# A change to a kernel

A Trainium2 kernel in Tile. Each change is traced through the code before it is run; then its result is given, and at the end why.

## The inputs

From the reference program:

~~~python
D_MODEL = 1024
BATCH = 1
SEQ = 1024
DEPTH = 1
HEAD_DIM = D_MODEL // 16
GLA_HEADS = 4
GLA_DK = HEAD_DIM // 2
GLA_DV = HEAD_DIM
GLA_GATE_RANK = 16
GLA_GATE_TAU = 16.0
GLA_CHUNK = 64
CONV_CH = 4 * HEAD_DIM
CONV_GROUPS = 4
CONV_WIDTH = 31
DIFF_HEADS = 4
DIFF_D = HEAD_DIM
Q_BLOCK = 128
D_MIX = GLA_HEADS * GLA_DV + CONV_CH + DIFF_HEADS * 2 * DIFF_D
IN_SPLITS = (GLA_HEADS * GLA_DK, GLA_HEADS * GLA_DK, GLA_HEADS * GLA_DV, GLA_GATE_RANK,
             GLA_HEADS * GLA_DV, 2 * CONV_CH, DIFF_HEADS * 2 * DIFF_D,
             DIFF_HEADS * 2 * DIFF_D, DIFF_HEADS * 2 * DIFF_D)
N_IN = sum(IN_SPLITS)
N_GROUPS = 4
EXPERTS_PER_GROUP = 4
N_EXPERTS = N_GROUPS * EXPERTS_PER_GROUP
TOP_K = 2
D_EXPERT = D_MODEL // 4
EPS = 1e-6
kernel_name = 'hymba_style_hybrid_gla_conv_diffattn_hmoe'
_drawn_inputs = setup_inputs
def setup_inputs(seed: int = 0) -> dict:
    key = jax.random.key(seed)
    ks = jax.random.split(key, 32)
    L, D, f32 = DEPTH, D_MODEL, jnp.float32
    def nrm(k, shape, scale):
        return jax.random.normal(k, shape, f32) * scale
    def gain(k, shape):
        return 1.0 + 0.02 * jax.random.normal(k, shape, f32)
    return {
        'x': nrm(ks[0], (BATCH, SEQ, D), 1.0),
        'mix_norm_g': gain(ks[1], (L, D)),
        'w_in': nrm(ks[2], (L, D, N_IN), D ** -0.5),
        'gla_gate_w': nrm(ks[3], (L, GLA_GATE_RANK, GLA_HEADS * GLA_DK), GLA_GATE_RANK ** -0.5),
        'gla_gate_b': nrm(ks[4], (L, GLA_HEADS * GLA_DK), 0.1),
        'gla_norm_g': gain(ks[5], (L, GLA_DV)),
        'conv_w': nrm(ks[6], (L, CONV_WIDTH, CONV_CH), CONV_WIDTH ** -0.5),
        'conv_b': nrm(ks[7], (L, CONV_CH), 0.02),
        'conv_norm_g': gain(ks[8], (L, CONV_CH)),
        'conv_norm_b': nrm(ks[9], (L, CONV_CH), 0.02),
        'diff_qnorm_g': gain(ks[10], (L, DIFF_D)),
        'diff_knorm_g': gain(ks[11], (L, DIFF_D)),
        'diff_lq1': nrm(ks[12], (L, DIFF_D), 0.1),
        'diff_lk1': nrm(ks[13], (L, DIFF_D), 0.1),
        'diff_lq2': nrm(ks[14], (L, DIFF_D), 0.1),
        'diff_lk2': nrm(ks[15], (L, DIFF_D), 0.1),
        'diff_subln_g': gain(ks[16], (L, 2 * DIFF_D)),
        'w_out': nrm(ks[17], (L, D_MIX, D), D_MIX ** -0.5),
        'ffn_norm_g': gain(ks[18], (L, D)),
        'router_group_w': nrm(ks[19], (L, D, N_GROUPS), D ** -0.5),
        'router_group_b': nrm(ks[20], (L, N_GROUPS), 0.01),
        'router_expert_w': nrm(ks[21], (L, D, N_EXPERTS), D ** -0.5),
        'router_expert_b': nrm(ks[22], (L, N_EXPERTS), 0.01),
        'expert_w_gate': nrm(ks[23], (L, N_EXPERTS, D, D_EXPERT), D ** -0.5),
        'expert_w_up': nrm(ks[24], (L, N_EXPERTS, D, D_EXPERT), D ** -0.5),
        'expert_w_down': nrm(ks[25], (L, N_EXPERTS, D_EXPERT, D), D_EXPERT ** -0.5),
    }
def setup_inputs(seed=0):
    import zlib
    import numpy as np
    out = dict(_drawn_inputs(seed))
    spreads = {}
    factors = {'gla_norm_g': 21.328,
     'conv_norm_g': 19.207,
     'conv_norm_b': 20.334,
     'diff_qnorm_g': 2.893,
     'diff_knorm_g': 3.466,
     'diff_lq2': 21.727,
     'diff_subln_g': 12.736,
     'router_group_b': 28.717,
     'router_expert_b': 27.687,
     'ffn_norm_g': 5.191}
    for name, (base, spread) in spreads.items():
        noise = np.random.default_rng([zlib.crc32(name.encode()), seed]).standard_normal(out[name].shape)
        drawn = base * np.exp(spread * noise) if base else spread * noise
        out[name] = __import__('jax').numpy.asarray(drawn.astype(out[name].dtype))
    for name, factor in factors.items():
        out[name] = (out[name] * factor).astype(out[name].dtype)
    return out
~~~

## The kernel

This version passes the check below. Parts that the changes do not touch are left out, as marked.

~~~python
import math
from contextlib import ExitStack
import concourse.bass as bass
import concourse.tile as tile
from concourse import mybir
from concourse._compat import with_exitstack
from concourse.masks import make_identity
FT = mybir.dt.float32
FR = mybir.dt.float32r
BF = mybir.dt.bfloat16
I32 = mybir.dt.int32
AF = mybir.ActivationFunctionType
OP = mybir.AluOpType
AX = mybir.AxisListType
S = 1024
D = 1024
NT = 8
KT = 8
EPS = 1e-6
NE = 16
# ... lines 21 to 28 stand in the diff
def bcast(ap, n):
    return bass.AP(tensor=ap.tensor, offset=ap.offset, ap=[[0, n]] + [list(x) for x in ap.ap])
class Ctx:
    pass
class Filler:
    def __init__(self):
        self.queue = []
        self.done = set()
    def add(self, key, gen):
        self.queue.append((key, gen))
    def fill(self, n):
        while n > 0 and self.queue:
            key, gen = self.queue[0]
            try:
                n -= next(gen)
            except StopIteration:
                self.queue.pop(0)
                self.done.add(key)
    def until(self, key):
        while key not in self.done:
            k, gen = self.queue[0]
            if next(gen, None) is None:
                self.queue.pop(0)
                self.done.add(k)
def rstd_small(K, pool, ss, n, name):
# ... lines 54 to 59 left out
    nc.vector.tensor_scalar(v, ss, 1.0 / n, EPS, op0=OP.mult, op1=OP.add)
# ... lines 61 to 63 left out
    nc.vector.scalar_tensor_tensor(y, a, 1.5, y, op0=OP.add, op1=OP.mult)
# ... lines 65 to 72 left out
def split(K, hi, lo, src, eng=None):
    K.nc.scalar.activation(hi, src, AF.Copy)
    (eng or K.nc.vector).tensor_tensor(lo, src, hi.bitcast(FT), op=OP.subtract)
def passes(hs, hm):
    return ((hs[0], hm[0]), (hs[0], hm[1]), (hs[1], hm[0]))
def setup(K):
    nc, c = K.nc, K.consts
    I = K.inp
# ... lines 81 to 91 left out
    pt = K.psum.tile([128, 4, 128], FT, name="ptp", tag="tr")
    nc.tensor.transpose(pt[:, 0, :R_END], rows, K.ident[:R_END, :R_END])
    K.par = c.tile([128, R_END], FT, name="par")
    nc.vector.tensor_copy(K.par, pt[:, 0, :R_END])
    K.qg = c.tile([128, 1], FT, name="qg")
    nc.vector.tensor_scalar(K.qg, K.par[:, R_QG:R_QG + 1], 0.125, None, op0=OP.mult)
    K.subg = c.tile([128, 1], FT, name="subg")
    nc.vector.tensor_scalar(K.subg, K.par[:, R_SUB:R_SUB + 1], 0.8, None, op0=OP.mult)
    K.identb = c.tile([128, 128], BF, name="identb")
    nc.vector.tensor_copy(K.identb, K.ident)
    K.maskb = c.tile([128, 128], BF, name="maskb")
    nc.gpsimd.memset(K.maskb, 0.0)
    nc.gpsimd.affine_select(K.maskb, K.maskb, pattern=[[-1, 128]], compare_op=OP.is_ge, fill=-1e30,
                            base=0, channel_multiplier=1)
    K.u16 = c.tile([128, 128], FT, name="u16")
    nc.gpsimd.memset(K.u16, 1.0 / 16.0)
    nc.gpsimd.affine_select(K.u16, K.u16, pattern=[[1, 128]], compare_op=OP.is_ge, fill=0.0,
# ... lines 109 to 116 left out
    nc.vector.tensor_reduce(ls, lp, axis=AX.X, op=OP.add)
    le = K.gp.tile([128, 2], FT, name="lame")
    nc.scalar.activation(le, ls, AF.Exp)
    K.nlam = c.tile([128, 1], FT, name="nlam")
    ld = K.gp.tile([128, 1], FT, name="lamd")
    nc.vector.tensor_tensor(ld, le[:, 1:2], le[:, 0:1], op=OP.subtract)
    nc.vector.tensor_scalar(K.nlam, ld, -0.2, None, op0=OP.add)
def load_x(K, i):
    K.x[i] = K.mix[:, (4, 5, 6, 7, 3, 2, 1, 0)[i], :]
    K.nc.sync.dma_start(K.x[i], K.inp["x"][0, i * 128:(i + 1) * 128, :])
def norm_start(K):
    nc = K.nc
    K.ident = K.consts.tile([128, 128], FT, name="ident")
    nc.scalar.preload_act_table_set("natural_log_exp_and_others")
    make_identity(nc, K.ident)
    K.eps = K.consts.tile([128, 1], FT, name="eps")
    nc.vector.memset(K.eps, EPS)
    K.x = {}
    load_x(K, 0)
    K.gmix = K.rowp.tile([128, D], FT, name="gmix", tag="grow")
    nc.scalar.dma_start(K.gmix, bcast(K.inp["mix_norm_g"].rearrange("o d -> (o d)"), 128))
    K.hn = []
    for p in range(4):
        K.hn.append((K.big.tile([128, KT, 256], FR, name=f"hnh{p}", tag="big"),
                     K.big.tile([128, KT, 256], FR, name=f"hnl{p}", tag="big")))
def norm_tile(K, i):
    nc = K.nc
    x = K.x[i]
    j = K.gp.tile([128, D], FT, name="xsq", tag="g1k", bufs=2)
    ss = K.small.tile([128, 1], FT, name="ss")
    nc.scalar.activation(j, x, AF.Square, accum_out=ss)
    r = rstd_small(K, K.small, ss, D, "xr")
    nc.vector.scalar_tensor_tensor(j, x, r, K.gmix, op0=OP.mult, op1=OP.mult)
    hh, hl = K.hn[i // 2]
    cs = slice((i % 2) * 128, (i % 2) * 128 + 128)
    for q in range(2):
        pt = K.psum.tile([128, 4, 128], FT, name="pt", tag="tr")
        for k in range(4):
            nc.tensor.transpose(pt[:, k, :], j[:, (q * 4 + k) * 128:(q * 4 + k + 1) * 128], K.ident)
        split(K, hh[:, q * 4:q * 4 + 4, cs], hl[:, q * 4:q * 4 + 4, cs], pt)
def load_w(K, cols, eng=None):
# ... lines 158 to 160 left out
    w = K.inp["w_in"][0].rearrange("(k p) c -> p k c", p=128)
    for q in range(4):
        raw = K.wraw.tile([128, 2, 384], FT, name="wraw")
        o = 0
        for a, b in cols:
            nc.sync.dma_start(raw[:, :, o:o + b - a], w[:, 2 * q:2 * q + 2, a:b])
            o += b - a
        hi = K.wsp.tile([128, 2, 384], FR, name="wh")
        lo = K.wsp.tile([128, 2, 384], FR, name="wl")
        split(K, hi[:, :, :n], lo[:, :, :n], raw[:, :, :n], eng or nc.gpsimd)
        out.append((hi, lo))
    return out
def proj_tok(K, W, n, i, ps):
    nc = K.nc
    cs = slice((i % 2) * 128, (i % 2) * 128 + 128)
    for k in range(KT):
        for t, (a, b) in enumerate(passes(K.hn[i // 2], W[k // 2])):
            nc.tensor.matmul(ps[:, :n], a[:, k, cs], b[:, k % 2, :n],
                             start=(k == 0 and t == 0), stop=(k == KT - 1 and t == 2))
            yield n
def proj_ch(K, W, c0, p, ps):
    nc = K.nc
    for k in range(KT):
        for t, (a, b) in enumerate(passes(W[k // 2], K.hn[p])):
            nc.tensor.matmul(ps, a[:, k % 2, c0:c0 + 128], b[:, k, :],
                             start=(k == 0 and t == 0), stop=(k == KT - 1 and t == 2))
            yield 256
def run(gen):
    for _ in gen:
        pass
def gla_proj(K, gp):
# ... lines 192 to 194 left out
    wh = gp.tile([128, 16, 128], FR, name="w2h", tag="ST").rearrange("p (k a) b -> p k (a b)", k=8)
    W2 = []
    for q in range(4):
        raw = K.wraw.tile([128, 2, 384], FT, name="wraw")
        nc.sync.dma_start(raw[:, :, :256], K.inp["w_in"][0].rearrange("(k p) c -> p k c", p=128)[:, 2 * q:2 * q + 2,
                                                                                         OFF_OG:OFF_CA])
        if q % 2 == 0:
            wl = gp.tile([128, 4, 256], FR, name="w2l", tag="qx", bufs=2)
        hi, lo = wh[:, 2 * q:2 * q + 2, :], wl[:, (q % 2) * 2:(q % 2) * 2 + 2, :]
        split(K, hi, lo, raw[:, :, :256], nc.gpsimd)
        W2.append((hi, lo))
# ... lines 206 to 208 left out
    K.gvt = [gv[:, i, :] for i in range(NT)]
    K.gog = gp.tile([128, NT, 256], FT, name="gog")
    K.lr = lr = gp.tile([128, NT, 16], FT, name="lr")
    norm_tile(K, 0)
    norm_tile(K, 1)
    for i in range(NT):
        ps = K.psum.tile([128, 512], FT, name="psA", tag="acc", bufs=2)
        run(proj_tok(K, W1, 272, i, ps))
        nc.scalar.activation(K.gvt[i], ps[:, :256], AF.Copy)
        nc.vector.tensor_copy(lr[:, i, :], ps[:, 256:272])
        if i + 2 < NT:
            norm_tile(K, i + 2)
        ps = K.psum.tile([128, 512], FT, name="psA", tag="acc", bufs=2)
        run(proj_tok(K, W2, 256, i, ps))
        og = gp.tile([128, 256], FT, name="ogr", bufs=2)
        nc.vector.tensor_copy(og, ps[:, :256])
        th = gp.tile([128, 256], FT, name="ogt", bufs=2)
        sigmoid(K, th, og)
        nc.gpsimd.tensor_tensor(K.gog[:, i, :], th, og, op=OP.mult)
    W3 = load_w(K, [(OFF_Q, OFF_V)])
    K.glrT = K.mix[:17, 6, :]
    nc.gpsimd.memset(K.glrT, 1.0)
    K.gla_la = K.mix[:, 7, :].rearrange("p (a b) -> p a b", b=128)
    K.gw = gw = gp.tile([17, 128], FT, name="gw")
    nc.scalar.dma_start(gw[:16], K.inp["gla_gate_w"][0])
    nc.scalar.dma_start(gw[16:17], K.inp["gla_gate_b"])
    K.gq = K.mix[:, 0, :]
    K.gk = K.mix[:, 1, :]
    for p in range(4):
        ps = K.psum.tile([128, 512], FT, name="psA", tag="acc", bufs=2)
        yield from proj_ch(K, W3, 0, p, ps[:, :256])
        nc.scalar.activation(K.gq[:, p * 256:(p + 1) * 256], ps[:, :256], AF.Copy, scale=32.0 ** -0.5)
        ps = K.psum.tile([128, 512], FT, name="psA", tag="acc", bufs=2)
        yield from proj_ch(K, W3, 128, p, ps[:, :256])
        nc.scalar.activation(K.gk[:, p * 256:(p + 1) * 256], ps[:, :256], AF.Copy)
def gla_gates(K, gp, F):
    nc = K.nc
    lr, gw = K.lr, K.gw
    for q in range(2):
        pt = K.psum.tile([128, 4, 128], FT, name="pt", tag="tr")
# ... lines 249 to 251 left out
    F.fill(12 * 256)
    for q in range(2):
        pz = K.psum.tile([128, 4, 128], FT, name="pz", tag="tr")
# ... lines 255 to 257 left out
        e = gp.tile([128, 4, 128], FT, name="sp", tag="g512", bufs=3)
# ... lines 259 to 262 left out
        F.fill(24 * 256)
    K.gb = K.mix[:, 3, :]
    for q in range(2):
        pb = K.psum.tile([128, 512], FT, name="pb", tag="tr")
# ... lines 267 to 270 left out
        F.fill(12 * 256)
def gla_masks(K, gp):
    nc = K.nc
    K.glm = {}
    for s in (64, 32, 16, 8, 4, 2, 1):
# ... lines 276 to 278 left out
        nc.gpsimd.affine_select(f, f, pattern=[[-2 * s, nb], [0, s]], compare_op=OP.is_ge, fill=0.0,
                                base=0, channel_multiplier=1)
        nc.gpsimd.affine_select(f, f, pattern=[[2 * s, nb], [0, s]], compare_op=OP.is_ge, fill=0.0,
# ... lines 282 to 284 left out
        K.glm[s] = m
    K.hind = gp.tile([128, 4], FT, name="hind")
    nc.gpsimd.memset(K.hind, 1.0)
    nc.gpsimd.affine_select(K.hind, K.hind, pattern=[[-32, 4]], compare_op=OP.is_ge, fill=0.0, base=0,
                            channel_multiplier=1)
    nc.gpsimd.affine_select(K.hind, K.hind, pattern=[[32, 4]], compare_op=OP.is_ge, fill=0.0, base=31,
                            channel_multiplier=-1)
    K.qx = []
    for b in range(2):
        t = gp.tile([128, 4, 4, 64], FT, name="qx", tag="qx", bufs=2)
        nc.gpsimd.memset(t, 0.0)
        K.qx.append(t)
def gla_half(K, gp, hf, st, F):
# ... lines 298 to 302 left out
    pd = K.psum.tile([128, 512], FT, name="pd", tag="tr")
    for c in range(4):
        nc.tensor.matmul(pd[:, c * 4:c * 4 + 4], qk[:, c * 128:(c + 1) * 128], K.hind, start=(c == 0), stop=(c == 3))
    F.fill(6 * 256)
# ... lines 307 to 311 left out
    for li, s in enumerate((64, 32, 16, 8, 4, 2, 1)):
# ... lines 313 to 324 left out
        for h in range(4):
            r = slice(32 * h, 32 * h + 32)
            nc.gpsimd.tensor_tensor(qx[r, h].rearrange("p c (n s) -> p (c n) s", s=s), qv[r, :, 1, :], dv[r, :, 1, :],
                                    op=OP.mult)
        F.fill(GLA_FILL * 256)
        pl = K.psum.tile([128, 1024], FT, name="pl", tag="sc")
# ... lines 331 to 347 left out
    pk = K.psum.tile([128, 4, 128], FT, name="pk", tag="tr")
    for c in range(4):
        nc.tensor.transpose(pk[:, c, :], db[:, c * 128:(c + 1) * 128], K.ident)
    F.fill(6 * 256)
# ... lines 352 to 355 left out
    pu = K.psum.tile([128, 1024], FT, name="pu", tag="sc")
# ... lines 357 to 363 left out
    for c in range(4):
        u = um[:, c].rearrange("p h d -> p (h d)")
        if states[-1] is None:
            states.append(u)
        else:
            ns = gp.tile([128, 256], FT, name="state", bufs=4)
            nc.vector.scalar_tensor_tensor(ns, states[-1], dec[:, c:c + 1], u, op0=OP.mult, op1=OP.add)
            states.append(ns)
    last = gp.tile([128, 256], FT, name="stlast")
    nc.vector.tensor_copy(last, states[-1])
    F.fill(20 * 256)
    po = K.psum.tile([128, 16, 64], FT, name="po", tag="sc")
    pof = po.rearrange("p a d -> p (a d)")
    for c in range(4):
        first = c % 2 == 0
        if states[c] is not None:
# ... lines 380 to 389 left out
    nc.vector.tensor_reduce(ss, on, axis=AX.X, op=OP.add)
# ... lines 391 to 394 left out
    F.fill(48 * 256 if hf == 0 else 72 * 256)
    for m in range(2):
        pt = K.psum.tile([128, 4, 128], FT, name="pt", tag="tr")
        for c in range(4):
            nc.tensor.transpose(pt[:, c, :], onf[:, c * 256 + m * 128:c * 256 + m * 128 + 128], K.ident)
        nc.scalar.activation(K.mix[:, m, t0:t0 + 512], pt.rearrange("p a b -> p (a b)"), AF.Copy,
                             scale=K.par[:, R_GLA:R_GLA + 1])
    return last
def conv_proj(K, cp):
    nc = K.nc
    K.z = K.mix[:, 6:8, :]
    for ct in range(2):
        W = load_w(K, [(OFF_CG + ct * 128, OFF_CG + ct * 128 + 128), (OFF_CA + ct * 128, OFF_CA + ct * 128 + 128)],
                   nc.vector)
# ... lines 409 to 415 stand in the diff
            nc.vector.tensor_tensor(K.z[:, ct, p * 256:(p + 1) * 256], th, ps[:, :256], op=OP.mult)
def conv_taps(K, cp, ct):
    nc = K.nc
    W = 31
    w = lambda t: K.par[:, R_CW + t * 2 + ct:R_CW + t * 2 + ct + 1]
    y, z = K.mix[:, 2 + ct, :], K.z[:, ct, :]
    nc.scalar.activation(y, z, AF.Identity, scale=w(W - 1), bias=K.par[:, R_CBIAS + ct:R_CBIAS + ct + 1])
    for t in range(W - 1):
        sh = W - 1 - t
        if ct == 0:
            nc.vector.scalar_tensor_tensor(y[:, sh:], z[:, :S - sh], w(t), y[:, sh:], op0=OP.mult, op1=OP.add)
        else:
            for a, b in ((sh, 512), (512, 1024)):
                tm = cp.tile([128, 512], FT, name="ctm")
# ... lines 430 to 436 stand in the diff
        y = K.mix[:, 2 + ct, cs]
# ... lines 438 to 444 stand in the diff
        nc.tensor.matmul(pv, K.bo, sq, start=True, stop=True)
# ... lines 446 to 452 stand in the diff
        nc.vector.tensor_tensor(r, y, r, op=OP.mult)
        nc.scalar.activation(a, r, AF.Identity, scale=K.par[:, R_CG + ct:R_CG + ct + 1],
                             bias=K.par[:, R_CB + ct:R_CB + ct + 1])
        sigmoid(K, r, a)
        nc.vector.tensor_tensor(y, r, a, op=OP.mult)
        yield
def conv_const(K, cp):
    nc = K.nc
    K.bo = bo = cp.tile([128, 128], FT, name="bo")
    nc.gpsimd.memset(bo, 1.0 / 64)
    nc.gpsimd.affine_select(bo[:, :64], bo[:, :64], pattern=[[0, 64]], compare_op=OP.is_ge, fill=0.0, base=63,
                            channel_multiplier=-1)
    nc.gpsimd.affine_select(bo[:, 64:], bo[:, 64:], pattern=[[0, 64]], compare_op=OP.is_ge, fill=0.0, base=-64,
# ... lines 466 to 468 left out
def head_start(K, ap, h):
    H = Head()
    H.h = h
    H.kT, H.vv, H.qT = {}, {}, {}
    H.W = None
    return H
def head_proj(K, ap, H, p):
    nc = K.nc
    h = H.h
    if H.W is None:
        H.W = load_w(K, [(OFF_DQ + h * 128, OFF_DQ + h * 128 + 128), (OFF_DK + h * 128, OFF_DK + h * 128 + 128),
                         (OFF_DV + h * 128, OFF_DV + h * 128 + 128)])
    half = p // 2
    if p % 2 == 0:
        H.kT[half] = [ap.tile([128, 512], FR, name="kT", bufs=6) for _ in range(2)]
        H.vv[half] = [ap.tile([128, 4, 128], FR, name="vv", bufs=6) for _ in range(2)]
    kT, vv = H.kT, H.vv
    pss = []
    st = K.small.tile([128, 2, 4], FT, name="qkss")
    for u in range(2):
        i = 2 * p + u
        ps = K.psum.tile([128, 512], FT, name="psA", tag="acc", bufs=2)
        for m, c in enumerate(proj_tok(K, H.W, 384, i, ps)):
            if m == 17 and K.pending is not None:
                K.pending()
                K.pending = None
            yield c
        qk = ap.tile([128, 4, 64], FT, name="qkr", bufs=3)
        nc.scalar.activation(qk, ps[:, :256].rearrange("p (a b) -> p a b", a=4), AF.Copy)
        split(K, vv[half][0][:, i % 4, :], vv[half][1][:, i % 4, :], ps[:, 256:384])
        sq = ap.tile([128, 4, 64], FT, name="qksq", bufs=1)
        nc.scalar.activation(sq, qk, AF.Square)
        nc.vector.tensor_reduce(st[:, u, :], sq, axis=AX.X, op=OP.add)
        pss.append(qk)
    rs = rstd_small(K, K.small, st.rearrange("p a b -> p (a b)"), 64, "qk")
    for u in range(2):
        nc.vector.tensor_tensor(pss[u], pss[u], rs[:, u * 4:u * 4 + 4].unsqueeze(2).to_broadcast([128, 4, 64]),
                                op=OP.mult)
    def finish():
        pt = K.psum.tile([128, 4, 128], FT, name="ptq", tag="tr")
        for u in range(2):
            qf = pss[u].rearrange("p a b -> p (a b)")
            nc.tensor.transpose(pt[:, u, :], qf[:, :128], K.ident)
            nc.tensor.transpose(pt[:, 2 + u, :], qf[:, 128:], K.ident)
        qT = H.qT[p] = [ap.tile([128, 256], FR, name="qT", bufs=4) for _ in range(2)]
        kd = [kT[half][e][:, (p % 2) * 256:(p % 2) * 256 + 256] for e in range(2)]
        for dst, src, g in ((qT, pt[:, 0:2, :], K.qg), (kd, pt[:, 2:4, :], K.par[:, R_KG:R_KG + 1])):
            sf = src.rearrange("p a b -> p (a b)")
# ... lines 517 to 523 stand in the diff
    sums = ap.tile([128, 2, 2], FT, name="sums", bufs=2)
    E = {}
# ... lines 526 to 532 stand in the diff
            for t, (a, b) in enumerate(passes(qT, kT[b0 // 512])):
                for m in range(2):
                    rows = slice(m * 64, m * 64 + 64)
                    nc.tensor.matmul(scs[m][:, b0:b0 + w], a[rows, u * 128:u * 128 + 128], b[rows, :w],
                                     start=(t == 0), stop=(t == 2 and not last))
        for m in range(2):
            nc.tensor.matmul(scs[m][:, n - 128:n], K.identb, K.maskb, start=False, stop=True)
        es = []
        for m in range(2):
            nm = K.small.tile([128, 1], FT, name="nm")
            nc.vector.tensor_reduce(nm, scs[m][:, :n], axis=AX.X, op=OP.max, negate=True)
            e = ap.tile([128, 1024], FT, name="e", tag="E", bufs=3)
            nc.scalar.activation(e[:, :n], scs[m][:, :n], AF.Exp, bias=nm, accum_out=sums[:, u, m:m + 1])
            es.append(e)
        rc = K.small.tile([128, 1], FT, name="rc")
        nc.vector.reciprocal(rc, sums[:, u, 1:2])
        cc = K.small.tile([128, 1], FT, name="cc")
        nc.vector.scalar_tensor_tensor(cc, sums[:, u, 0:1], K.nlam, rc, op0=OP.mult, op1=OP.mult)
        nc.vector.scalar_tensor_tensor(es[0][:, :n], es[1][:, :n], cc, es[0][:, :n], op0=OP.mult, op1=OP.add)
        E[u] = es[0]
    def trans(u):
        i = 2 * p + u
        for j0 in range(0, i + 1, 4):
            nj = min(4, i + 1 - j0)
            pa = K.psum.tile([128, 4, 128], FT, name="pa", tag="tr")
            for j in range(nj):
                nc.tensor.transpose(pa[:, j, :], E[u][:, (j0 + j) * 128:(j0 + j + 1) * 128], K.ident)
            for jj in range(0, nj, 2):
# ... lines 561 to 567 stand in the diff
    F.fill(fills[0] * 384)
# ... lines 569 to 578 stand in the diff
    po = K.psum.tile([128, 512], FT, name="poT", tag="acc", bufs=2)
    for j in range(2 * p + 2):
        c0 = 128 if j == 2 * p + 1 else 0
        for t, (a, b) in enumerate(passes(vv[j // 4], aT[j // 2])):
            nc.tensor.matmul(po[:, c0:256], a[:, j % 4, :], b[:, j % 2, c0:], start=(j == 0 and t == 0),
                             stop=(j == 2 * p + 1 and t == 2))
    oT = ap.tile([128, 256], FT, name="oT", bufs=1)
    nc.scalar.activation(oT, po[:, :256], AF.Copy)
    on = ap.tile([128, 2, 128], FT, name="on2", bufs=1)
    def tail1():
        pt = K.psum.tile([128, 4, 128], FT, name="pto", tag="tr")
        os = K.small.tile([128, 2], FT, name="os")
        osq = ap.tile([128, 128], FT, name="osq2", bufs=1)
# ... lines 592 to 596 left out
        r1 = K.small.tile([128, 2], FT, name="r1")
        nc.vector.reciprocal(r1, sums[:, :, 0])
        vr = K.small.tile([128, 2], FT, name="vr")
        nc.vector.tensor_tensor(vr, r1, r1, op=OP.mult)
        nc.vector.tensor_tensor(vr, vr, os, op=OP.mult)
        rr = rstd_small(K, K.small, vr, 128, "os")
        nc.vector.tensor_tensor(rr, rr, r1, op=OP.mult)
        for u in range(2):
            nc.vector.tensor_scalar(on[:, u, :], on[:, u, :], rr[:, u:u + 1], None, op0=OP.mult)
    def tail2():
        pt2 = K.psum.tile([128, 4, 128], FT, name="pto2", tag="tr")
        for u in range(2):
            nc.tensor.transpose(pt2[:, u, :], on[:, u, :], K.ident)
# ... lines 610 to 646 stand in the diff
        for k in range(KT):
# ... lines 648 to 670 stand in the diff
                nc.tensor.transpose(pt[:, k, :], tt[:, (q * 4 + k) * 128:(q * 4 + k + 1) * 128], K.ident)
            nc.scalar.activation(tT[:, q * 4:q * 4 + 4, :], pt, AF.Copy)
        def logits():
            pl = K.psum.tile([128, 512], FT, name="plg", tag="tr")
# ... lines 675 to 682 stand in the diff
    nc.gpsimd.iota(K.first4, pattern=[[-1, 4]], base=8, channel_multiplier=0, allow_small_or_imprecise_dtypes=True)
    K.iota = c.tile([128, 128], FT, name="iota")
    nc.gpsimd.iota(K.iota, pattern=[[1, 128]], base=0, channel_multiplier=0, allow_small_or_imprecise_dtypes=True)
    K.k128 = c.tile([128, 7], FT, name="k128")
    nc.gpsimd.iota(K.k128, pattern=[[128, 7]], base=128, channel_multiplier=0, allow_small_or_imprecise_dtypes=True)
    K.low = c.tile([128, 16, 16], FT, name="low")
    nc.gpsimd.memset(K.low, 1.0)
    nc.gpsimd.affine_select(K.low, K.low, pattern=[[1, 16], [-1, 16]], compare_op=OP.is_gt, fill=0.0, base=0,
                            channel_multiplier=0)
    K.tri = c.tile([128, 128], BF, name="tri")
    nc.gpsimd.memset(K.tri, 1.0)
    nc.gpsimd.affine_select(K.tri, K.tri, pattern=[[1, 128]], compare_op=OP.is_gt, fill=0.0, base=0,
                            channel_multiplier=-1)
    K.ones = c.tile([128, 128], BF, name="ones")
    nc.gpsimd.memset(K.ones, 1.0)
    K.tok1 = c.tile([128, NT], FT, name="tok1")
    nc.gpsimd.iota(K.tok1, pattern=[[128, NT]], base=1, channel_multiplier=1, allow_small_or_imprecise_dtypes=True)
    K.pidx = c.tile([128, 1], FT, name="pidx")
    nc.gpsimd.iota(K.pidx, pattern=[[1, 1]], base=0, channel_multiplier=1, allow_small_or_imprecise_dtypes=True)
    K.dummy = c.tile([128, 1], FT, name="dummy")
    nc.vector.tensor_scalar(K.dummy, K.pidx, float(S + 1), None, op0=OP.add)
def route(K):
    nc, c = K.nc, K.rl
    v = nc.vector
    L = K.L
    def bc(a, shape):
        return a.to_broadcast(shape)
    def T(shape, name, dt=FT):
        return c.tile(shape, dt, name=name)
    def P(shape, name, dt=FT):
        return K.rc.tile(shape, dt, name=name)
    def first_max(src, name):
        n = src.shape[1]
        m = T([128, n], name + "m")
        v.tensor_reduce(m, src, axis=AX.X, op=OP.max)
        e = T([128, n, 4], name + "e")
        v.tensor_tensor(e, src, bc(m.unsqueeze(2), [128, n, 4]), op=OP.is_equal)
        v.tensor_tensor(e, e, bc(K.first4.unsqueeze(1), [128, n, 4]), op=OP.mult)
        f = T([128, n], name + "f")
        v.tensor_reduce(f, e, axis=AX.X, op=OP.max)
        o = T([128, n, 4], name + "o")
        v.tensor_tensor(o, e, bc(f.unsqueeze(2), [128, n, 4]), op=OP.is_equal)
        return m, o
    gl = L[:, :, :4]
    gm, go = first_max(gl, "g")
    ge = T([128, NT, 4], "ge")
    v.tensor_tensor(ge, gl, bc(gm.unsqueeze(2), [128, NT, 4]), op=OP.subtract)
    nc.scalar.activation(ge, ge, AF.Exp)
    gs = T([128, NT], "gs")
    v.tensor_reduce(gs, ge, axis=AX.X, op=OP.add)
    pg = T([128, NT], "pgr")
    v.reciprocal(pg, gs)
    es = T([128, NT, 4, 4], "es")
    v.tensor_tensor(es, L[:, :, 4:].rearrange("p t (g e) -> p t g e", g=4), bc(go.unsqueeze(3), [128, NT, 4, 4]),
                    op=OP.mult)
    el = T([128, NT, 4], "el")
    v.tensor_reduce(el, es.rearrange("p t g e -> p t e g"), axis=AX.X, op=OP.add)
    em = T([128, NT], "em")
# ... lines 741 to 743 left out
    esum = T([128, NT], "esum")
    v.tensor_reduce(esum, el, axis=AX.X, op=OP.add)
    v.reciprocal(esum, esum)
    v.tensor_tensor(el, el, bc(esum.unsqueeze(2), [128, NT, 4]), op=OP.mult)
    m1, o1 = first_max(el, "a")
    el2 = T([128, NT, 4], "el2")
    v.scalar_tensor_tensor(el2, o1, -2.0, el, op0=OP.mult, op1=OP.add)
    m2, o2 = first_max(el2, "b")
    den = T([128, NT], "den")
    v.tensor_tensor(den, m1, m2, op=OP.add)
    v.reciprocal(den, den)
    v.tensor_tensor(den, den, pg, op=OP.mult)
    pay = T([128, NT, 2, 2], "pay")
# ... lines 757 to 759 left out
    O = T([128, NT, 2, 4, 4], "O")
    for s, o in ((0, o1), (1, o2)):
# ... lines 762 to 764 left out
    M = T([128, NT + 1, 16], "M", BF)
    v.memset(M[:, NT, :], 0.0)
    v.tensor_tensor(M[:, :NT, :], Of[:, :, 0], Of[:, :, 1], op=OP.add)
    pr = K.psum.tile([128, 512], FT, name="pr", tag="acc", bufs=2)
# ... lines 769 to 773 left out
    R = T([128, 9, 16], "R")
    v.tensor_copy(R, pr3)
    n = R[:, 8, :]
    cm = T([128, 16, 7], "cm")
    v.tensor_tensor(cm, bc(n.unsqueeze(2), [128, 16, 7]), bc(K.k128.unsqueeze(1), [128, 16, 7]), op=OP.is_gt)
    ov = T([128, 16], "ov")
    v.tensor_reduce(ov, cm, axis=AX.X, op=OP.add)
    vm = T([128, 16, 16], "vm")
    v.tensor_tensor(vm, K.low, bc(ov.unsqueeze(1), [128, 16, 16]), op=OP.mult)
    ve = T([128, 16], "ve")
    v.tensor_reduce(ve, vm, axis=AX.X, op=OP.add)
    vend = T([128, 16], "vend")
    v.tensor_tensor(vend, ve, ov, op=OP.add)
    X3 = T([128, 3, 16], "X3")
    v.tensor_copy(X3[:, 0, :], K.iota[:, :16])
    v.tensor_scalar(X3[:, 1, :], ve, 15.0, None, op0=OP.add)
    v.tensor_tensor(X3[:, 1, :], X3[:, 1, :], K.iota[:, :16], op=OP.subtract)
    q3 = T([128, 3, NT * 2], "q3")
    tmp = T([128, NT * 2, 16], "qtmp")
# ... lines 793 to 795 left out
    v.tensor_reduce(q3[:, 2, :], tmp, axis=AX.X, op=OP.add)
    for a in range(2):
        v.tensor_tensor(tmp, Oa, bc(X3[:, a, :].unsqueeze(1), [128, NT * 2, 16]), op=OP.mult)
        v.tensor_reduce(q3[:, a, :], tmp, axis=AX.X, op=OP.add)
    ri = T([128, NT * 2], "ri", I32)
    v.tensor_copy(ri, q3[:, 2, :])
    lc = T([128, 2, NT * 2], "lc", I32)
    v.tensor_scalar(lc[:, 0, :], ri, 127, None, op0=OP.bitwise_and)
    v.tensor_scalar(lc[:, 1, :], ri, 7, None, op0=OP.arith_shift_right)
    lf = T([128, 2, NT * 2], "lf")
    v.tensor_copy(lf, lc)
    tl = T([128, NT * 2], "tl")
    v.tensor_tensor(tl, q3[:, 1, :], lf[:, 1, :], op=OP.add)
    t2 = T([128, NT * 2], "t2")
# ... lines 810 to 819 stand in the diff
    ohl = K.ring[-1].tile([128, 2048], FT, name="mraw").rearrange("p (a b) -> p a b", b=128)
    v.tensor_tensor(ohl, bc(K.iota.unsqueeze(1), [128, NT * 2, 128]), bc(lf[:, 0, :].unsqueeze(2), [128, NT * 2, 128]),
                    op=OP.is_equal)
    pi = K.psum.tile([128, 512], FT, name="pi", tag="acc", bufs=2)
    for a in range(NT * 2):
        nc.tensor.matmul(pi[:, :2 * NTILE], ohl[:, a, :], ohp[:, a].rearrange("p a t -> p (a t)"), start=(a == 0),
                         stop=(a == NT * 2 - 1))
    tk = T([128, NTILE], "tk")
    v.tensor_scalar(tk, pi[:, :NTILE], -1.0, None, op0=OP.add)
    K.gidx = P([128, NTILE], "gidx", I32)
    v.tensor_scalar(K.gidx, tk, 0.0, None, op0=OP.max)
    K.gates = P([128, NTILE], "gates")
    v.tensor_copy(K.gates, pi[:, NTILE:2 * NTILE])
    ng = T([128, NTILE], "ng")
    v.tensor_scalar(ng, tk, 0.0, K.dummy, op0=OP.is_lt, op1=OP.mult)
    K.sidx = P([128, NTILE], "sidx", I32)
    v.tensor_tensor(K.sidx, tk, ng, op=OP.add)
    ce = T([128, NOV, 16], "ce")
    v.tensor_tensor(ce, bc(vend.unsqueeze(1), [128, NOV, 16]), bc(K.iota[:, :NOV].unsqueeze(2), [128, NOV, 16]),
                    op=OP.is_le)
    eid = T([128, NOV], "eid")
    v.tensor_reduce(eid, ce, axis=AX.X, op=OP.add)
    v.tensor_scalar(eid, eid, 15.0, 128.0, op0=OP.min, op1=OP.mult)
    K.widx = P([128, NOV], "widx", I32)
    v.tensor_scalar(K.widx, eid, K.pidx, None, op0=OP.add)
    K.nov = P([128, 1], "nov", I32)
    v.tensor_copy(K.nov, vend[:, 15:16])
def expert_weights(K, e, dyn=None):
    nc = K.nc
    srcs = [K.inp[n][0] for n in ("expert_w_gate", "expert_w_up", "expert_w_down")]
    raws = []
    for a, s in enumerate(srcs):
        rp = K.ring[K.nraw % len(K.ring)]
        K.nraw += 1
        raw = rp.tile([128, 2048], FT, name="mraw")
        if dyn is None:
            nc.sync.dma_start(raw, s[e].rearrange("(p k) f -> p (k f)", p=128))
        else:
            rows = s.rearrange("e (p k) f -> (e p) (k f)", p=128)
            nc.gpsimd.indirect_dma_start(out=raw, out_offset=None, in_=rows,
                                         in_offset=bass.IndirectOffsetOnAxis(ap=K.widx[:, dyn:dyn + 1], axis=0))
        raws.append(raw)
    W = []
    for hf in range(2):
        t = [K.mw.tile([128, 4, 2, 256], FR, name=f"mw{x}") for x in range(2)]
        for a in range(2):
            src = raws[a][:, hf * 1024:(hf + 1) * 1024].rearrange("p (k f) -> p k f", k=4)
            split(K, t[0][:, :, a, :], t[1][:, :, a, :], src)
        W.append(t)
    t = [K.mw.tile([128, 4, 2, 256], FR, name=f"mw{x}") for x in range(2)]
    for k in range(2):
        f = [z.rearrange("p a b c -> p (a b c)")[:, k * 1024:(k + 1) * 1024] for z in t]
        split(K, f[0], f[1], raws[2][:, k * 1024:(k + 1) * 1024], nc.gpsimd if k else None)
    W.append(t)
    return W
def moe_gather(K, j):
    nc = K.nc
    xg = K.page.tile([128, D], FT, name="xg", tag="pg")
    nc.gpsimd.indirect_dma_start(out=xg, out_offset=None, in_=K.td,
                                 in_offset=bass.IndirectOffsetOnAxis(ap=K.gidx[:, j:j + 1], axis=0))
    return xg
def moe_xt(K, xg):
    nc = K.nc
    xT = [K.op.tile([128, KT, 128], FR, name="xT", tag="mx", bufs=4) for _ in range(2)]
    xv = xg.rearrange("p (d k) -> p k d", k=KT)
    for q in range(2):
        pt = K.psum.tile([128, 4, 128], FT, name="pt", tag="tr")
        for k in range(4):
            nc.tensor.transpose(pt[:, k, :], xv[:, q * 4 + k, :], K.ident)
        split(K, xT[0][:, q * 4:q * 4 + 4, :], xT[1][:, q * 4:q * 4 + 4, :], pt)
    return xT
def moe_gu(K, W, xT, j):
    nc, mp = K.nc, K.mp
    ps = K.psum.tile([128, 512], FT, name="pgu", tag="acc", bufs=2)
    for k in range(KT):
        for t, (a, b) in enumerate(passes(xT, W[k // 4])):
            nc.tensor.matmul(ps, a[:, k, :], b[:, k % 4].rearrange("p a f -> p (a f)"), start=(k == 0 and t == 0),
                             stop=(k == KT - 1 and t == 2))
    sg = mp.tile([128, 256], FT, name="sg", bufs=2)
    nc.scalar.activation(sg, ps[:, :256], AF.Silu)
    hid = mp.tile([128, 256], FT, name="hid", bufs=2)
    nc.vector.tensor_tensor(hid, sg, ps[:, 256:], op=OP.mult)
    return hid
def moe_ht(K, hid):
    nc, mp = K.nc, K.mp
    hv = hid.rearrange("p (d k) -> p k d", k=2)
    pt = K.psum.tile([128, 4, 128], FT, name="pth", tag="tr")
    for k in range(2):
        nc.tensor.transpose(pt[:, k, :], hv[:, k, :], K.ident)
    hT = [mp.tile([128, 2, 128], FR, name="hT", bufs=4) for _ in range(2)]
# ... lines 910 to 917 stand in the diff
        for k in range(2):
            for t, (a, b) in enumerate(passes(hT, wd)):
                nc.tensor.matmul(py[:, c * 512:(c + 1) * 512], a[:, k, :], b[:, k, c * 512:(c + 1) * 512],
                                 start=(k == 0 and t == 0), stop=(k == 1 and t == 2))
    gt = K.gates[:, j:j + 1]
    nc.scalar.activation(y[:, :512], py[:, :512], AF.Copy, scale=gt)
    nc.vector.tensor_scalar(y[:, 512:], py[:, 512:], gt, None, op0=OP.mult)
    nc.gpsimd.indirect_dma_start(out=K.out, out_offset=bass.IndirectOffsetOnAxis(ap=K.sidx[:, j:j + 1], axis=0),
                                 in_=y, in_offset=None, bounds_check=S + 127, compute_op=OP.add)
def moe_run(K, tiles):
    n = len(tiles)
    xg, xT, W, hid = {}, {}, {}, {}
# ... lines 930 to 948 left out
    moe_run(K, [(e, None, e) for e in range(NE)] + [(None, o, NE + o) for o in range(OV_ALWAYS)])
# ... lines 950 to 953 left out
def pool(K, st, name, bufs=1, space=None, side=None):
    kw = dict(name=name, bufs=bufs)
    if space is None:
        kw["reuse_waits"] = "tile"
    if side:
        kw["side"] = side
    if space is not None:
        kw["space"] = space
    return st.enter_context(K.tc.tile_pool(**kw))
@with_exitstack
def hybrid_kernel(ctx, tc, inp, out):
    K = Ctx()
    K.tc, K.nc, K.inp, K.out = tc, tc.nc, inp, out
    nc = K.nc
    ps = ctx.enter_context(tc.tile_pool(name="psum", bufs=2, space=bass.MemoryType.PSUM))
    K.psum = ps
    K.consts = pool(K, ctx, "consts")
    K.small = pool(K, ctx, "small", 4)
    dram = pool(K, ctx, "dram", 1, bass.MemoryType.DRAM)
    K.td = dram.tile([S, D], FT, name="td")
    K.rc = pool(K, ctx, "rc")
    sl, sm, sw, sg = ExitStack(), ExitStack(), ExitStack(), ExitStack()
# ... lines 976 to 982 stand in the diff
    K.wraw = pool(K, sw, "wrawp", 2, side="right")
    K.wsp = pool(K, sw, "wspp", 5, side="right")
    cp = pool(K, sm, "convp")
    K.gp = gp = pool(K, sg, "glap")
    K.rowp = pool(K, sg, "rowp")
    norm_start(K)
    F.add("qk", gla_proj(K, gp))
    F.fill(1)
    setup(K)
    conv_const(K, cp)
    gla_masks(K, gp)
    F.add("cu", conv_proj(K, cp))
    gla_gates(K, gp, F)
    F.until("qk")
    st = gla_half(K, gp, 0, None, F)
    gla_half(K, gp, 1, st, F)
    sg.close()
    ap = pool(K, sm, "attnp")
    steps = [(h, p) for h in range(4) for p in range(4)]
# ... lines 1002 to 1020 stand in the diff
        if n < 8:
            for _ in range(4):
                next(conv[0], None)
        if n < 12:
            for _ in range(3):
# ... lines 1026 to 1051 stand in the diff
        K.mp = pool(K, s1, "mp")
        B = pool(K, s1, "mrawB", RAW_B)
        K.ring = [A] * RAW_A + [B] * RAW_B
        K.nraw = 0
        with ExitStack() as s2:
            K.rl = pool(K, s2, "rl")
            route(K)
        moe(K)
        order.close()
        moe_rest(K)
    so.close()
_INS = ['x', 'mix_norm_g', 'w_in', 'gla_gate_w', 'gla_gate_b', 'gla_norm_g', 'conv_w', 'conv_b', 'conv_norm_g',
        'conv_norm_b', 'diff_qnorm_g', 'diff_knorm_g', 'diff_lq1', 'diff_lk1', 'diff_lq2', 'diff_lk2',
        'diff_subln_g', 'w_out', 'ffn_norm_g', 'router_group_w', 'router_group_b', 'router_expert_w',
        'router_expert_b', 'expert_w_gate', 'expert_w_up', 'expert_w_down']
def kernel(**inputs):
# ... lines 1068 to 1078 left out
    out = nc.dram_tensor("out_0_dram", (S + 128, D), _mybir.dt.float32, kind="ExternalOutput").ap()
# ... lines 1080 to 1082 left out
    return r.results[0]["out_0_dram"][:S].reshape(1, S, D)
~~~

## The check

Each version is built for the chip and then run in the instruction-level simulator with its race detector on. The run must end, and the outputs must be finite and agree with the reference within bounds. A version can fail by a data race, a semaphore race, a deadlock, NaN or inf, wrong values, a read of memory that it has not written, or a refusal by the build. The simulator fills memory that was never written with NaN and refuses most reads of bytes that still belong to an earlier tile. Tile gives a tile its slot at its first write; tiles of one tag take their slots in the order in which the code first writes them, while other ready work may be reordered; a deadlock over slots is found when the kernel is built.

## Change 1, to the kernel above

~~~diff
--- before.py
+++ after.py
@@ -21,8 +21,9 @@
 NOV = 15
 OV_ALWAYS = 8
 GLA_FILL = 10
-RAW_A = 4
-RAW_B = 5
+RAW_A = 5
+RAW_B = 4
+FILLS = ((10, 8, 6, 6), (12, 10, 10, 10), (18, 12, 12, 12), (24, 14, 14, 14))
 OFF_Q, OFF_K, OFF_V, OFF_LR, OFF_OG = 0, 128, 256, 512, 528
 OFF_CA, OFF_CG, OFF_DQ, OFF_DK, OFF_DV = 784, 1040, 1296, 1808, 2320
 R_CG, R_CB, R_CBIAS, R_CW, R_QG, R_KG, R_SUB, R_GLA, R_END = 0, 2, 4, 6, 68, 69, 70, 71, 72
@@ -409,7 +410,7 @@
         for p in range(4):
             ps = K.psum.tile([128, 512], FT, name="psA", tag="acc", bufs=2)
             yield from proj_ch(K, W, 0, p, ps[:, :256])
-            th = cp.tile([128, 256], FT, name="cth", bufs=2)
+            th = cp.tile([128, 512], FT, name="cth", tag="cn", bufs=2)[:, :256]
             sigmoid(K, th, ps[:, :256])
             ps = K.psum.tile([128, 512], FT, name="psA", tag="acc", bufs=2)
             yield from proj_ch(K, W, 128, p, ps[:, :256])
@@ -430,7 +431,7 @@
                 nc.gpsimd.tensor_scalar(tm[:, :b - a], z[:, a - sh:b - sh], w(t), None, op0=OP.mult)
                 nc.gpsimd.tensor_tensor(y[:, a:b], y[:, a:b], tm[:, :b - a], op=OP.add)
         yield
-def conv_norm(K, cp, ap, ct):
+def conv_norm(K, cp, ct):
     nc = K.nc
     for hf in range(2):
         cs = slice(hf * 512, hf * 512 + 512)
@@ -438,7 +439,7 @@
         pm = K.psum.tile([128, 512], FT, name="pm", tag="tr")
         nc.tensor.matmul(pm, K.bo, y, start=True, stop=True)
         nc.vector.tensor_tensor(y, y, pm, op=OP.subtract)
-        sq = ap.tile([128, 1024], FT, name="csq", tag="E", bufs=3)[:, :512]
+        sq = cp.tile([128, 512], FT, name="csq", tag="cn", bufs=2)
         nc.scalar.activation(sq, y, AF.Square)
         yield
         pv = K.psum.tile([128, 512], FT, name="pv", tag="tr")
@@ -446,7 +447,7 @@
         r = sq
         nc.scalar.activation(r, pv, AF.Ln, bias=K.eps)
         nc.scalar.activation(r, r, AF.Exp, scale=-0.5)
-        a = ap.tile([128, 1024], FT, name="ca", tag="E", bufs=3)[:, :512]
+        a = cp.tile([128, 512], FT, name="ca", tag="cn", bufs=2)
         nc.vector.scalar_tensor_tensor(a, r, -0.5, r, op0=OP.mult, op1=OP.mult)
         nc.vector.scalar_tensor_tensor(a, pv, EPS, a, op0=OP.add, op1=OP.mult)
         nc.vector.scalar_tensor_tensor(r, a, 1.5, r, op0=OP.add, op1=OP.mult)
@@ -517,7 +518,7 @@
             nc.scalar.activation(dst[0], sf, AF.Copy, scale=g)
             nc.vector.scalar_tensor_tensor(dst[1], sf, g, dst[0].bitcast(FT), op0=OP.mult, op1=OP.subtract)
     K.pending = finish
-def head_attn(K, ap, H, p, F, prev_tail, fills, nxt):
+def head_attn(K, ap, H, p, F, prev_tail, fills, nxt, after=None):
     nc = K.nc
     h, kT, vv, qT = H.h, H.kT, H.vv, H.qT[p]
     aT = {}
@@ -526,7 +527,11 @@
     def scores(u):
         i = 2 * p + u
         n = (i + 1) * 128
-        scs = [K.psum.tile([128, 1024], FT, name="sc", tag="sc") for _ in range(2)]
+        if n <= 512:
+            sp = K.psum.tile([128, 1024], FT, name="sc", tag="sc")
+            scs = [sp[:, m * 512:m * 512 + 512] for m in range(2)]
+        else:
+            scs = [K.psum.tile([128, 1024], FT, name="sc", tag="sc") for _ in range(2)]
         for b0 in range(0, n, 512):
             w = min(512, n - b0)
             last = b0 + w == n
@@ -561,7 +566,7 @@
                 w = min(2, nj - jj)
                 key = (j0 + jj) // 2
                 if key not in aT:
-                    aT[key] = [ap.tile([128, 2, 256], FR, name="aT", bufs=10) for _ in range(2)]
+                    aT[key] = [ap.tile([128, 2, 256], FR, name="aT", bufs=8) for _ in range(2)]
                 hi, lo = (t[:, :w, u * 128:u * 128 + 128] for t in aT[key])
                 split(K, hi, lo, pa[:, jj:jj + w, :])
     scores(0)
@@ -569,10 +574,12 @@
     prev_tail[0]()
     scores(1)
     F.fill(fills[1] * 384)
-    prev_tail[1]()
     trans(0)
     F.fill(fills[2] * 384)
+    prev_tail[1]()
     trans(1)
+    if after is not None:
+        after()
     F.fill(fills[3] * 384)
     if nxt is not None:
         F.until(nxt)
@@ -610,37 +617,38 @@
         nc.scalar.activation(K.mix[:, 4 + h, p * 256:(p + 1) * 256], pt2[:, 0:2, :].rearrange("p a b -> p (a b)"),
                              AF.Copy, scale=K.subg)
     return tail1, tail2
-def load_wout(K):
-    nc = K.nc
-    K.wo = []
+def load_wout(K, q):
+    nc = K.nc
     w = K.inp["w_out"][0].rearrange("(k p) c -> p k c", p=128)
-    for q in range(4):
-        hi = K.big.tile([128, 2, 1024], FR, name=f"woh{q}", tag="big")
-        lo = K.big.tile([128, 2, 1024], FR, name=f"wol{q}", tag="big")
-        for k in range(2):
-            raw = K.page.tile([128, 1024], FT, name="woraw", tag="pg")
-            nc.sync.dma_start(raw, w[:, 2 * q + k, :])
-            split(K, hi[:, k, :], lo[:, k, :], raw, nc.gpsimd)
-        K.wo.append((hi, lo))
+    hi = K.big.tile([128, 2, 1024], FR, name=f"woh{q}", tag="big")
+    lo = K.big.tile([128, 2, 1024], FR, name=f"wol{q}", tag="big")
+    for k in range(2):
+        for c in (slice(0, 512), slice(512, 1024)):
+            raw = K.wraw.tile([128, 2, 384], FT, name="wraw").rearrange("p a b -> p (a b)")[:, :512]
+            nc.sync.dma_start(raw, w[:, 2 * q + k, c])
+            split(K, hi[:, k, c], lo[:, k, c], raw, nc.gpsimd)
+    K.wo.append((hi, lo))
+    return
+    yield
 def out_consts(K):
     nc = K.nc
-    K.gffn = K.rcp.tile([128, D], FT, name="gffn")
+    K.gffn = K.op.tile([128, D], FT, name="gffn")
     nc.scalar.dma_start(K.gffn, bcast(K.inp["ffn_norm_g"].rearrange("o d -> (o d)"), 128))
-    K.wr = wr = K.rcp.tile([128, KT, 20], FT, name="wr")
+    K.wr = wr = K.op.tile([128, KT, 20], FT, name="wr")
     nc.scalar.dma_start(wr[:, :, :4], K.inp["router_group_w"][0].rearrange("(k p) c -> p k c", p=128))
     nc.scalar.dma_start(wr[:, :, 4:], K.inp["router_expert_w"][0].rearrange("(k p) c -> p k c", p=128))
-    K.rb = rb = K.rcp.tile([128, 20], FT, name="rb")
+    K.rb = rb = K.op.tile([128, 20], FT, name="rb")
     nc.scalar.dma_start(rb[:, :4], bcast(K.inp["router_group_b"].rearrange("o d -> (o d)"), 128))
     nc.scalar.dma_start(rb[:, 4:], bcast(K.inp["router_expert_b"].rearrange("o d -> (o d)"), 128))
-    K.L = K.rcp.tile([128, NT, 20], FT, name="L")
-def out_proj(K, op, i, big):
+    K.L = K.op.tile([128, NT, 20], FT, name="L")
+    K.after1 = K.after2 = None
+def out_proj(K, i, page, big):
     nc = K.nc
     ts = slice(i * 128, i * 128 + 128)
-    mx = [op.tile([128, KT, 128], FR, name="mx", bufs=4) for _ in range(2)]
+    mx = [K.op.tile([128, KT, 128], FR, name="mx", bufs=4) for _ in range(2)]
     split(K, mx[0], mx[1], K.mix[:, :, ts])
-    x = K.page.tile([128, D], FT, name="x2", tag="pg")
-    nc.sync.dma_start(x, K.inp["x"][0, ts, :])
-    h = op.tile([128, D], FT, name="h", bufs=2)
+    h = page.tile([128, D], FT, name="h", tag="pg")
+    nc.sync.dma_start(h, K.inp["x"][0, ts, :])
     pb = K.psum.tile([128, 1024], FT, name="psO2", tag="sc") if big else None
     for c in range(2):
         ps = pb[:, c * 512:(c + 1) * 512] if big else K.psum.tile([128, 512], FT, name="psO", tag="acc", bufs=2)
@@ -648,23 +656,24 @@
             for t, (a, b) in enumerate(passes(mx, K.wo[k // 2])):
                 nc.tensor.matmul(ps, a[:, k, :], b[:, k % 2, c * 512:(c + 1) * 512], start=(k == 0 and t == 0),
                                  stop=(k == KT - 1 and t == 2))
-                if c * 24 + k * 3 + t == 27 and K.pending is not None:
-                    K.pending()
-                    K.pending = None
-                if c * 24 + k * 3 + t == 42 and K.pending2 is not None:
-                    K.pending2()
-                    K.pending2 = None
+                if c * 24 + k * 3 + t == 27 and K.after1 is not None:
+                    K.after1()
+                    K.after1 = None
+                if c * 24 + k * 3 + t == 42 and K.after2 is not None:
+                    K.after2()
+                    K.after2 = None
                 yield 512
-        nc.vector.tensor_tensor(h[:, c * 512:(c + 1) * 512], ps, x[:, c * 512:(c + 1) * 512], op=OP.add)
+        hc = h[:, c * 512:(c + 1) * 512]
+        nc.vector.tensor_tensor(hc, ps, hc, op=OP.add)
     nc.sync.dma_start(K.out[ts, :], h)
-    tt = K.page.tile([128, D], FT, name="tt", tag="pg")
+    tt = page.tile([128, D], FT, name="tt", tag="pg")
     ss = K.small.tile([128, 1], FT, name="hs")
     nc.scalar.activation(tt, h, AF.Square, accum_out=ss)
     r = rstd_small(K, K.small, ss, D, "hr")
     nc.vector.scalar_tensor_tensor(tt, h, r, K.gffn, op0=OP.mult, op1=OP.mult)
-    nc.sync.dma_start(K.td[ts, :], tt)
+    nc.scalar.dma_start(K.td[ts, :], tt)
     def finish():
-        tT = K.tTp.tile([128, KT, 128], FT, name="tT")
+        tT = page.tile([128, KT, 128], FT, name="tT", tag="pg")
         for q in range(2):
             pt = K.psum.tile([128, 4, 128], FT, name="pt", tag="tr")
             for k in range(4):
@@ -675,8 +684,8 @@
             for k in range(KT):
                 nc.tensor.matmul(pl[:, :20], tT[:, k, :], K.wr[:, k, :], start=(k == 0), stop=(k == KT - 1))
             nc.vector.tensor_tensor(K.L[:, i, :], pl[:, :20], K.rb, op=OP.add)
-        K.pending2 = logits
-    K.pending = finish
+        K.after2 = logits
+    K.after1 = finish
 def route_consts(K):
     nc, c = K.nc, K.rcp
     K.first4 = c.tile([128, 4], FT, name="first4")
@@ -810,10 +819,10 @@
     v.scalar_tensor_tensor(t2, lf[:, 1, :], 1.0, tl, op0=OP.min, op1=OP.mult)
     v.tensor_tensor(tl, t2, q3[:, 0, :], op=OP.add)
     NTILE = NE + NOV
-    oht = T([128, NT * 2, NTILE], "oht")
+    oht = K.mp.tile([128, D], FT, name="y", bufs=2)[:, :NT * 2 * NTILE].rearrange("p (a t) -> p a t", t=NTILE)
     v.tensor_tensor(oht, bc(K.iota[:, :NTILE].unsqueeze(1), [128, NT * 2, NTILE]),
                     bc(tl.unsqueeze(2), [128, NT * 2, NTILE]), op=OP.is_equal)
-    ohp = T([128, NT * 2, 2, NTILE], "ohp")
+    ohp = K.mp.tile([128, D], FT, name="y", bufs=2)[:, :NT * 4 * NTILE].rearrange("p (a b t) -> p a b t", b=2, t=NTILE)
     for a in range(2):
         v.tensor_tensor(ohp[:, :, a, :], oht,
                         bc(pay.rearrange("p t s a -> p (t s) a")[:, :, a:a + 1], [128, NT * 2, NTILE]), op=OP.mult)
@@ -910,8 +919,8 @@
     split(K, hT[0], hT[1], pt[:, :2, :])
     return hT
 def moe_down(K, W, hT, j):
-    nc = K.nc
-    y = K.op.tile([128, D], FT, name="y", tag="h", bufs=2)
+    nc, mp = K.nc, K.mp
+    y = mp.tile([128, D], FT, name="y", bufs=2)
     wd = [z.rearrange("p a b c -> p (a b c)").rearrange("p (k d) -> p k d", k=2) for z in W[2]]
     py = K.psum.tile([128, 1024], FT, name="py", tag="sc")
     for c in range(2):
@@ -976,7 +985,7 @@
     order = ExitStack()
     order.enter_context(tc.manual_schedule(engines={mybir.EngineType.PE}))
     F = Filler()
-    K.pending = K.pending2 = None
+    K.pending = None
     K.mixp = pool(K, sl, "mixp")
     K.big = pool(K, sl, "bigp", 8)
     K.mix = K.mixp.tile([128, 8, S], FT, name="mix")
@@ -1002,19 +1011,26 @@
     heads = [head_start(K, ap, h) for h in range(4)]
     F.until("cu")
     conv = [conv_taps(K, cp, ct) for ct in range(2)]
-    norms = [conv_norm(K, cp, ap, ct) for ct in range(2)]
+    norms = [conv_norm(K, cp, ct) for ct in range(2)]
+    K.wo = []
     for n, (h, p) in enumerate(steps):
         F.add(n, head_proj(K, ap, heads[h], p))
+        if h == 3:
+            F.add(("wo", p), load_wout(K, p))
     F.until(1)
     nop = lambda: None
     tail = (nop, nop)
     for n, (h, p) in enumerate(steps):
         if n == 14:
+            F.until(("wo", 3))
             sw.close()
             so = ExitStack()
-            K.page = pool(K, so, "pagep", 3, side="right")
-            K.op = op = pool(K, so, "outp", side="right")
-            load_wout(K)
+            K.op = pool(K, so, "outp", side="right")
+            K.page = pool(K, so, "pagep", 4, side="right")
+            out_consts(K)
+            outs = [out_proj(K, i, K.page, False) for i in range(2)]
+            F.add("o0", outs[0])
+            F.add("o1", outs[1])
         if K.pending is not None and p not in heads[h].qT:
             K.pending()
             K.pending = None
@@ -1026,26 +1042,26 @@
                 next(conv[1], None)
         if 8 <= n < 12:
             next(norms[0], None)
-        if 12 <= n:
+        if 12 <= n < 14:
             next(norms[1], None)
-        tail = head_attn(K, ap, heads[h], p, F, tail, (12, 12, 12, 12), n + 2 if n + 2 < 16 else None)
+            next(norms[1], None)
+        tail = head_attn(K, ap, heads[h], p, F, tail, FILLS[p], (n + 2 if n in (3, 7, 11, 13) else n + 1) if n < 14 else None)
     tail[0]()
-    for _ in range(4):
-        next(norms[1], None)
+    F.fill(20 * 512)
     tail[1]()
+    F.until("o1")
     sm.close()
     K.rcp = pool(K, so, "rcp", side="right")
-    K.tTp = pool(K, sl, "tTp", 1)
     A = pool(K, so, "mrawA", RAW_A, side="right")
-    out_consts(K)
+    page = pool(K, sl, "page2", 6)
     route_consts(K)
-    zt = K.tTp.tile([128, D], FT, name="zt", tag="tT")
+    zt = page.tile([128, D], FT, name="zt", tag="pg")
     nc.gpsimd.memset(zt, 0.0)
     nc.scalar.dma_start(out[S:S + 128, :], zt)
-    for i in range(NT):
-        run(out_proj(K, op, i, True))
-    K.pending()
-    K.pending2()
+    for i in range(2, NT):
+        run(out_proj(K, i, page, True))
+    K.after1()
+    K.after2()
     sl.close()
     with ExitStack() as s1:
         K.mw = pool(K, s1, "mwp", 4)
~~~

### Trace

1. The diff in order.
 - Constants: `RAW_A` 4 to 5, `RAW_B` 5 to 4, new `FILLS`.
 - `conv_proj`, `conv_norm`: scratch moves to `cp` tag "cn", 2 slots of 2 KiB.
 - `head_attn`: new `after`; `scores` packs both maps into one "sc" tile for n <= 512; `aT` 10 to 8 buffers; `prev_tail[1]` moves after `trans(0)`.
 - `load_wout(K, q)`: a generator per quarter, staging through "wraw".
 - `out_consts`: constants move to `K.op`.
 - `out_proj`: page argument, h in place on x, `after1`/`after2`, td store on the scalar queue, tT in "pg".
 - `route`: oht and ohp borrow `mp` tag "y"; `moe_down` takes y from `mp`.
 - Driver: wo queued after head 3's projections, two out_proj generators filled at n = 14 and 15, new pools.

2. "cn": can two slots jam? One half of `conv_norm` writes csq, then ca, then ends with `y = r*a`; the next csq needs only the previous csq slot. In `conv_proj` each cth dies at its product. No third tile is live. `norms[1]` gets two `next` calls at n = 12 and two at n = 13, covering its four yields. conv[1] needs 30 calls and gets them at 3 per step by n = 9, before its norm.

3. Packed scores. A [128,1024] fp32 tile is two 2 KiB banks; `sp[:, m*512:m*512+512]` gives map m its own bank. For n = 512 there is one b0, and each bank gets its own `start=(t == 0)`. The Trainium skill's PSUM page says that a start clears bits only in the output's bank, so map 1's start leaves map 0 intact. The two row halves (rows 0-63 and 64-127) write different banks, so the row-tile collision on that page does not arise. The mask matmul still closes each group. ACT on map 0 and DVE on map 1 also touch different banks.

4. Projection run-ahead. A `head_proj` yields 48 times at 384. `FILLS` sums: 30, 42, 54, 66, total 192 = four projections. Starting with 0 and 1 done: after n=0, 30 yields of proj 2; after n=1, 72, so 24 into proj 3; after n=2, 126, so 30 into proj 4; after n=3, 192, and proj 5 is completed by `F.until(5)`. Does proj 6 start early and claim kT/vv slots that head 0 still holds? Fill stops exactly at proj 5's last yield, so it does not. qT has 4 slots: finish(4) runs at m == 17 of proj 5 during attn 3, taking qT2's slots, already free. At n=13 `F.until(15)` runs finish(14) inside proj 15, taking qT12's slots. finish(15) stays pending through n=14 and is called at n=15 because p=3 is absent from `qT`. Every attention finds its qT.

5. `aT` with 8 buffers: p=3 needs keys 0 to 3, two tiles each, exactly 8. The previous step's PV matmuls precede this step's transposes on PE, so the slots come free. E: u=0 holds es0, its es1 dies, and u=1 uses the third slot plus es1's. `prev_tail[1]` later: `on` is rewritten only by the following tail1, after this tail2.

6. `load_wout`: `return` before `yield` makes the body run at the first `next`. `fill` catches StopIteration and `until` sees None, both marking it done. "big" has 8 slots, all hn. Quarter 0 runs after proj 12, hn[0]'s last reader, so woh0/wol0 have two slots; quarters 1 to 3 follow proj 13 to 15 likewise. The raw view is 768 floats cut to 512, matching `w[:, 2*q+k, c]`. `F.until(("wo", 3))` comes before `sw.close()`, so wraw and W are finished with when the pool closes.

7. Early out_proj(0) and (1) read tokens 0-255 of all eight mix rows. Are rows 4-7 complete? Head 3, p=0 is n=12; its tail2 is issued inside attn 13, before the generators are added at n=14. Rows 2 and 3 are finished at n=13, rows 0 and 1 by GLA. K.wo has all four quarters.
 "acc" holds at most one paused psO plus one poT; poT is drained by the oT copy without needing psO to end. "pg" with 4: h0, tt0, h1, tT0, then tt1 takes h0's slot, whose readers (store, square, scale) were all issued earlier. mx: 2+2 of 4.
 Yields: n=14 gives 14+9+9+9 = 41, n=15 gives 18+11+11+11 = 51, and `F.until("o1")` completes the 96 before `sm.close()`. finish(1) is called at trip 27 of out_proj(2), with K.page still open. The last `after1`, `after2` precede `sl.close()`.

8. h in place: the DMA writes all of h; `hc = ps + hc` reads the same elements it writes. `K.L` is filled for all i by the logits closures and lives in `so`, open through `route`. The td stores remain Tile-tracked accesses on another issuing queue; the gather's wait is on their completion.

9. Space at n=14: `cp` +2048, `aT` -4096. Right side old: page 12288 + mx 16384 + h 8192 = 36864. New: gffn 4096 + wr 640 + rb 96 + L 640 + mx 16384 + page 16384 = 38240, i.e. +1376. Net -672, so this phase is no tighter.
 After `sm.close()`: 38240 + rcp 2208 + A 40960 + page2 24576 + mix 32768 + big 65536 = 204288. Printed consts are about 1952, rc 480, small roughly 2700: near 209420 against about 212992. It fits, though small's hidden tiles make this approximate.

10. Route phase: right +1376 + 8192 (fifth A) less the 5472 of constants leaving rcp = +4096; left: B -8192, mp y +8192; rl -1984 -3968. Net -1856. oht is 496 and ohp 992 floats of a 1024-float y; two live tiles use two slots, freed by the `pi` matmuls before any y of moe_down. `K.ring[-1]` is still B. In the GLA phase `cp` grows by 2048 beside glap, whose total cannot be formed from the printed lines.

11. Weighing. No printed line yields a race, stale read or slot cycle. The riskiest new access is the early out_proj reading `K.mix[:, :, ts]` while head 3 is unfinished; the n=13 issue of `prev_tail[1]` and both `norms[1]` pairs close it for tokens 0-255. Remaining risk is space in the GLA phase and the thin margin with page2. The expectation is that the version passes.

Verdict before the run: it passes the check (chance of passing: 80 in 100).

### Result

The version passed the check.

## Why change 1 passed

A near version was refused by the build:

~~~text
ValueError: Not enough space for pool "rl" with 14.3125 kb per partition, max_allocated=0 in MemoryType.SB. There was 4.46875 kb per partition left
  Pool allocated at kernel.py:971
  line 1097, in kernel: hybrid_kernel(tc, args, out)
~~~

From that version to this one:

~~~diff
--- before.py
+++ after.py
@@ -23,5 +23,5 @@
 GLA_FILL = 10
 RAW_A = 5
-RAW_B = 5
+RAW_B = 4
 FILLS = ((10, 8, 6, 6), (12, 10, 10, 10), (18, 12, 12, 12), (24, 14, 14, 14))
 OFF_Q, OFF_K, OFF_V, OFF_LR, OFF_OG = 0, 128, 256, 512, 528
@@ -820,8 +820,8 @@
     v.tensor_tensor(tl, t2, q3[:, 0, :], op=OP.add)
     NTILE = NE + NOV
-    oht = T([128, NT * 2, NTILE], "oht")
+    oht = K.mp.tile([128, D], FT, name="y", bufs=2)[:, :NT * 2 * NTILE].rearrange("p (a t) -> p a t", t=NTILE)
     v.tensor_tensor(oht, bc(K.iota[:, :NTILE].unsqueeze(1), [128, NT * 2, NTILE]),
                     bc(tl.unsqueeze(2), [128, NT * 2, NTILE]), op=OP.is_equal)
-    ohp = T([128, NT * 2, 2, NTILE], "ohp")
+    ohp = K.mp.tile([128, D], FT, name="y", bufs=2)[:, :NT * 4 * NTILE].rearrange("p (a b t) -> p a b t", b=2, t=NTILE)
     for a in range(2):
         v.tensor_tensor(ohp[:, :, a, :], oht,
~~~

Space while `rl` is open inside `route` is the place where the near version ran out. The near version kept `RAW_B = 5` and took both one-hot tables from `rl`; the message says `rl` wanted 14.3125 KiB with 4.46875 left, a shortfall of 9.84375 KiB.

This version makes two cuts. One `mraw` buffer of 2048 floats goes, which is 8 KiB. `oht` (16 * 31 floats, 1984 bytes) and `ohp` (3968 bytes) leave `rl`, which is 5.8125 KiB. So `rl` needs 8.5 KiB against 12.46875 left, with 3.96875 to spare. Neither cut alone suffices: 12.46875 is below 14.3125, and 8.5 is above 4.46875.

Borrowing costs nothing, since `mp` already reserves two `y` slots of 1024 floats for `moe_down`. The tables need 496 and 992 floats and are live together in exactly two slots. The last reader of `oht` is the vector product that fills `ohp`, the last readers of `ohp` are the `pi` matmuls, and `moe_down` first writes `y` only after `route`. The rule is that all open SBUF pools must fit one partition together; it comes from the message.

On a chip. No chip run of this version is shown, and a pass in the simulator leaves that open.

The trace in hindsight. The forecast was right. Step 10 decided it: it recounted the route phase as net -1856 bytes, and found the tables fit two `y` slots. The message agrees: the near version stands 12288 bytes above the earlier kernel and lacks 10080, so that kernel had 2208 spare and this one 4064, which is 1856 more.

These details are false, and none changes the verdict. Step 10 has the `pi` matmuls free both tables, but they read `ohl` and `ohp`; `oht` is last read by the product that fills `ohp`. Step 4 has `F.until(15)` run finish(14), but the fills of n=13 give 42 yields, 18 to proj 14 and 24 to proj 15, so m == 17 of proj 15 is reached in the last fill. Step 7 has `F.until("o1")` complete the 96 yields, but 92 are taken by the end of n=15 and `F.fill(20 * 512)` takes the last four. Step 9's "small roughly 2700" is too high: twelve tags of four 32-byte slots take 1536 bytes; step 10's glap total rested on left-out lines; the pass settles both space doubts. Step 11 ranked the early `out_proj` read and other space phases first, while the near failure was in `rl`. No second fault was named.

To carry over. When a change adds ring buffers or moves constants between pools, add up every SBUF pool open at each phase, including a short-lived one such as `rl`. When scratch borrows another pool's tag, check its size, how many such tiles live at once, and the last reader before the tag's usual owner writes.
